# A change to a kernel

A Trainium2 kernel in Tile. Each change is traced through the code before it is run; then its result is given, and at the end why.

## The inputs

From the reference program:

~~~python
D_MODEL = 1024
BATCH = 1
SEQ = 512
DEPTH = 1
N_META = 16
EPS = 1e-6
D_HY = 512
HY_GROUPS = 8
HY_SHORT = 3
HY_EMB = 33
HY_BANDS = (HY_EMB - 1) // 2
HY_FFN = 64
HY_TARGET = 1e-2
HY_DECAY_HI = 0.3
HY_DECAY_LO = 1.5
D_RG = 1024
RG_HEADS = 8
RG_HEAD_DIM = D_RG // RG_HEADS
RG_CONV = 4
RG_C = 8.0
PEER_HEADS = 8
N_KEYS = 128
N_EXPERTS = N_KEYS * N_KEYS
D_KEY = 256
D_HALF = D_KEY // 2
PEER_TOPK = 16
PEER_CHUNK = 16
D_IN = 3 * D_HY + 2 * D_RG + 2 * D_MODEL
kernel_name = 'hybrid_hyena_rglru_peer_encoder'
~~~

The reference program's inputs, by name, type and shape:

~~~text
x: float32 [1, 512, 1024]
meta: float32 [16, 1024]
g_final: float32 [1024]
g_mix: float32 [1, 1024]
w_in: float32 [1, 1024, 5632]
b_gate: float32 [1, 2048]
hy_conv_w: float32 [1, 3, 1536]
hy_conv_b: float32 [1, 1536]
hy_w1: float32 [1, 33, 64]
hy_b1: float32 [1, 64]
hy_w2: float32 [1, 64, 64]
hy_b2: float32 [1, 64]
hy_w3: float32 [1, 64, 1024]
hy_b3: float32 [1, 1024]
hy_freq: float32 [1, 2, 64]
hy_skip: float32 [1, 512]
hy_out: float32 [1, 512, 1024]
rg_conv_w: float32 [1, 2, 4, 1024]
rg_conv_b: float32 [1, 2, 1024]
rg_gate_w: float32 [1, 2, 2, 8, 128, 128]
rg_gate_b: float32 [1, 2, 2, 1024]
rg_lambda: float32 [1, 2, 1024]
rg_out: float32 [1, 1024, 1024]
w_out: float32 [1, 1024, 1024]
g_ffn: float32 [1, 1024]
peer_wq: float32 [1, 1024, 2048]
peer_keys: float32 [1, 8, 2, 128, 128]
peer_u: float32 [1, 16384, 1024]
peer_v: float32 [1, 16384, 1024]
~~~

## The kernel

This version passes the check below. Parts that the changes do not touch are left out, as marked.

~~~python
import math
from contextlib import ExitStack
import numpy as np
import concourse.bass as bass
import concourse.tile as tile
from concourse import mybir
F32 = mybir.dt.float32
F16 = mybir.dt.float16
U32 = mybir.dt.uint32
AF = mybir.ActivationFunctionType
OP = mybir.AluOpType
AX = mybir.AxisListType
PSUM = bass.MemoryType.PSUM
DRAM = bass.MemoryType.DRAM
D = 1024
SEQ = 512
META = 16
L = SEQ + META
# ... lines 19 to 22 left out
NK = 128
TOPK = 16
MAGIC = 12582912.0
FN = 5
FC = 106
# ... lines 28 to 37 stand in the diff
S_C = 64.0
S_E = 16.0
S_Y = 4.0
S_YH = 16.0
S_HO = 1024.0
S_XC = 32.0
S_RGW = 512.0
S_YR = 16.0
S_M = 32.0
S_KEY = 512.0
S_G = 4096.0
S_P = 64.0
S_V = 128.0
VEC = {}
_o = 0
for _n, _c in (('g_mix', 8), ('g_ffn', 8), ('g_final', 8), ('b_gate', 16), ('hy_conv_w', 36), ('hy_conv_b', 12),
# ... lines 54 to 57 left out
class Kernel:
    def __init__(self, ctx, tc, a, out, dbg=None):
        self.ctx, self.tc, self.nc, self.a, self.out = ctx, tc, tc.nc, a, out
        self.dbg = dbg
        self.keep = ctx.enter_context(tc.tile_pool(name="keep", bufs=1))
        self.wp = ctx.enter_context(tc.tile_pool(name="wp", bufs=1))
# ... lines 64 to 69 left out
    def dump(self, name, ap):
        if self.dbg is not None and name in self.dbg:
            self.nc.sync.dma_start(self.dbg[name], ap)
    def split(self, hi, lo, src, s):
        self.nc.scalar.activation(hi, src, AF.Copy, scale=s)
        self.nc.vector.scalar_tensor_tensor(lo, src, s, hi, op0=OP.mult, op1=OP.subtract)
    def mm3(self, ps, lh, ll, rh, rl, first, last):
        mm = self.nc.tensor.matmul
        mm(ps, lh, rh, start=first, stop=False)
# ... lines 79 to 85 stand in the diff
            src, s, n, dst = self.jobs[self.nl]
            t = self.wp.tile([128, D], F32, name="wf", bufs=self.WF)
            self.nc.sync.dma_start(t[:, :n], src)
            self.loaded[self.nl] = t
            self.nl += 1
    def w_prep(self, upto):
        while self.nr <= min(upto, len(self.jobs) - 1):
            i = self.nr
            self.w_load(i)
            src, s, n, dst = self.jobs[i]
            t = self.loaded.pop(i)
            if dst is None:
                h = self.wp.tile([128, 2, D], F16, name="wh", bufs=self.WH)
# ... lines 99 to 101 left out
                hi, lo = dst()
                self.ready[i] = None
            self.split(hi, lo, t[:, :n], s)
            self.nr += 1
            self.w_load(i + self.WF)
# ... lines 107 to 117 stand in the diff
        nc.vector.scalar_tensor_tensor(t, ms, -0.5, y, op0=OP.mult, op1=OP.mult)
        nc.vector.tensor_tensor(t, t, y, OP.mult)
        nc.vector.scalar_tensor_tensor(y, t, 1.5, y, op0=OP.add, op1=OP.mult)
    def norm_apply(self, pool, tag, x, g, rs, dst, n):
        nc = self.nc
        prev = None
        for c in range(9):
            if c < 8:
                nt = pool.tile([128, n], F32, name="nt_" + g, tag=tag, bufs=2)
                nc.vector.scalar_tensor_tensor(nt, x(c), self.vec(g, c), rs, op0=OP.mult, op1=OP.mult)
                nc.scalar.activation(dst[:, 0, c, :], nt, AF.Copy, scale=S_N)
            if prev is not None:
                nc.vector.scalar_tensor_tensor(dst[:, 1, c - 1, :], prev, S_N, dst[:, 0, c - 1, :],
                                               op0=OP.mult, op1=OP.subtract)
            prev = nt
    def vec(self, name, i=0, n=1):
        o, c = VEC[name]
        return self.vt[:, o + i:o + i + n]
    def sin_args(self, pool, ps, bias, freq):
# ... lines 137 to 143 left out
        c2 = float(np.float32(np.round((2 * math.pi - c1) * 2 ** 21) / 2 ** 21))
        c3 = float(np.float32(2 * math.pi - c1 - c2))
# ... lines 146 to 155 left out
        ps = psum.tile([128, 2, 512], F32, name="ps_f", tag="pg")
# ... lines 157 to 162 left out
    def filter_taps(self, p, psum, w3, h2, pq, dec):
# ... lines 164 to 190 left out
        for j in range(FN):
            ps = mms(j)
            if prev is not None:
# ... lines 194 to 198 left out
    def filter_dft(self, p, psum, hy, pq, kri):
        nc, a = self.nc, self.a
        kcs = []
        def load(f):
            if f < FN:
                kc = p.tile([FC, 2, 2, FN, FC], F16, name="kc", bufs=3)
                nc.sync.dma_start(kc, a["kdft"][f])
                kcs.append(kc)
# ... lines 207 to 209 left out
        for f in range(FN):
# ... lines 211 to 219 left out
            nc.scalar.activation(kr, ps[:FC], AF.Copy, scale=1.0 / (S_K * S_C))
            kri.append(kr)
            yield
    def flush_evac(self):
        if self.evac is not None:
            f, self.evac = self.evac, None
            f()
    def proj(self, psum, full, evac, bg=()):
# ... lines 228 to 230 left out
        ps = psum.tile([128, 2, 512], F32, name="ps_p", tag="pp")
        n = self.n
        for c in range(8):
            lh, ll = w[:, 0, c * 128:(c + 1) * 128], w[:, 1, c * 128:(c + 1) * 128]
            if full:
                for x, y in ((lh, 0), (lh, 1), (ll, 0)):
                    for h in range(2):
                        nc.tensor.matmul(ps[:, h, :HL], x, n[:, y, c, h * HL:(h + 1) * HL],
                                         start=(c == 0 and x is lh and y == 0), stop=(c == 7 and x is ll))
# ... lines 240 to 245 left out
    def front(self, xt, acc):
        nc, tc, a, keep = self.nc, self.tc, self.a, self.keep
        ctx = ExitStack()
        psum = ctx.enter_context(tc.tile_pool(name="psf", bufs=2, space=PSUM))
        fr = ctx.enter_context(tc.tile_pool(name="fr", bufs=1))
        jobs = self.jobs
        w_in = a["w_in"]
        def add(src, s, n=D, dst=None):
            jobs.append((src, s, n, dst))
# ... lines 255 to 268 left out
        for i in range(4):
            def d(i=i):
                v = p3["rgw"].rearrange("p s u j -> p s (u j)")
                return v[:, 0, i * D:(i + 1) * D], v[:, 1, i * D:(i + 1) * D]
            add(a["rg_gate_w"][:, i * D:(i + 1) * D], S_RGW, D, d)
# ... lines 274 to 282 left out
        for i in range(4):
            jobs.append((a["wq"][i], S_W, D, None))
        for i in range(2):
            jobs.append((a["keys"][:, i * D:(i + 1) * D], S_KEY, D,
                         lambda i=i: (self.ksv[:, 0, i * D:(i + 1) * D], self.ksv[:, 1, i * D:(i + 1) * D])))
        for i in range(4, 16):
            jobs.append((a["wq"][i], S_W, D, None))
        self.u0 = len(jobs)
        for i in range(128):
            jobs.append((a["peer_u"][i], S_W, D, None))
        self.v0 = len(jobs)
        for i in range(128):
            jobs.append((a["peer_v"][i], S_V, D, None))
# ... lines 296 to 298 left out
        n = fr.tile([128, 2, 8, L], F16, name="n", tag="n")
        self.n = n
        y_hy = fr.tile([128, 2, 4, SEQ], F16, name="y_hy")
        p2 = ctx.enter_context(ExitStack())
        hy = p2.enter_context(tc.tile_pool(name="hy", bufs=1))
        kri = []
        pf = ctx.enter_context(ExitStack())
        fp = pf.enter_context(tc.tile_pool(name="filt", bufs=1, side="right"))
        hs = fp.tile([FFN + 1, L + 2 * FFN + 4], F32, name="hs")
        nc.sync.dma_start(hs, a["hy_small"][:, :L + 2 * FFN + 4])
        for c in range(0, 8, 2):
            nc.sync.dma_start(xt[:, c:c + 2, :], a["ht"][:, c:c + 2, :])
        nc.sync.dma_start(self.vt, a["vecs"])
# ... lines 312 to 319 stand in the diff
        h1 = fp.tile([FFN, L], F32, name="h1")
        h2 = fp.tile([FFN + 1, L], F32, name="h2")
        pq = fp.tile([FC, 2, 2, FN, D_HY], F16, name="pq")
        dec = fp.tile([FC, FN, D_HY], F32, name="dec")
# ... lines 324 to 330 left out
        with tc.tile_pool(name="nrm", bufs=1, side="right") as np_:
            pn = psum.tile([128, 2, 512], F32, name="ps_n", tag="pp")
            sq = None
            for c in range(8):
# ... lines 335 to 342 left out
                for h in range(2):
                    nc.tensor.matmul(pn[:, h, :HL], self.ones, t[:, h * HL:(h + 1) * HL], start=c == 0, stop=c == 7)
            self.w_prep(0)
            rs = np_.tile([128, L], F32, name="rs")
            self.rsqrt_mean(np_, pn, L, rs)
            next(mlp[0], None)
            next(mlp[1])
            self.norm_apply(np_, "nt", lambda c: xt[:, c, :], 'g_mix', rs, n, L)
# ... lines 351 to 354 left out
        def conv3(ps, blk, dst, lo):
# ... lines 356 to 358 left out
            nc.scalar.activation(pad[:, 1:L + 1].rearrange("p (h w) -> p h w", h=2), ps[:, :, :HL], AF.Copy,
                                 scale=1.0 / (S_N * S_W))
            m = L - lo
            nc.scalar.activation(dst, pad[:, 1 + lo:1 + lo + m], AF.Identity, scale=self.vec('hy_conv_w', 12 + blk),
                                 bias=self.vec('hy_conv_b', blk))
            for j in (0, 2):
                nc.vector.scalar_tensor_tensor(dst, pad[:, j + lo:j + lo + m], self.vec('hy_conv_w', 12 * j + blk), dst,
# ... lines 366 to 383 left out
        for _ in bg:
            pass
        for _ in dft:
            pass
        pf.close()
        rx = ctx.enter_context(tc.tile_pool(name="rx", bufs=1, side="right"))
        xctx = ctx.enter_context(ExitStack())
        x0 = xctx.enter_context(tc.tile_pool(name="x0p", bufs=1, side="right")).tile([128, 4, SEQ], F32, name="x0")
        sp = self.small_params()
        bg = self.hyena_conv(psum, hy, u, x0, kri, y_hy)
        for i in range(4):
# ... lines 395 to 401 stand in the diff
            self.proj(psum, False, ev_gelu, (bg, sp))
        self.flush_evac()
        for _ in bg:
            pass
        for _ in sp:
# ... lines 407 to 410 left out
        l3 = ctx.enter_context(tc.tile_pool(name="l3", bufs=1))
        rgw = l3.tile([128, 2, 32, 128], F16, name="rgw")
        p3["rgw"] = rgw
        y_rg = l3.tile([128, 2, 8, SEQ], F16, name="y_rg")
        with tc.tile_pool(name="ru", bufs=1, side="right") as ru:
            rgx = {}
            gts = [[], []]
            def ev_r(ps, h):
                t = ru.tile([128, L + 6], F32, name="rgx", bufs=4)
                nc.gpsimd.memset(t[:, 0:3], 0.0)
                nc.gpsimd.memset(t[:, L + 3:L + 6], 0.0)
                nc.scalar.activation(t[:, 3:L + 3].rearrange("p (h w) -> p h w", h=2), ps[:, :, :HL], AF.Copy,
                                     scale=1.0 / (S_N * S_W))
# ... lines 424 to 430 stand in the diff
            for i, (kind, o) in enumerate(seq):
                if i == 2:
                    self.w_prep(rgw_job)
                if i == 3:
                    self.wi += 4
                b = (bg,) if i and int(i * self.RGP) > int((i - 1) * self.RGP) else ()
# ... lines 437 to 441 left out
            for _ in bg:
                pass
        self.dump("yrg", y_rg)
        mp = ctx.enter_context(tc.tile_pool(name="mp", bufs=1, side="right"))
        mg = fr.tile([128, 2, 8, SEQ], F16, name="mg", tag="n")
        for i in range(8):
# ... lines 448 to 458 left out
            ma = mp.tile([128, SEQ], F32, name="ma", bufs=2)
            mb = mp.tile([128, SEQ], F32, name="mb", bufs=2)
# ... lines 461 to 466 left out
        for i in range(8):
# ... lines 468 to 473 left out
            if 2 <= i <= 6:
                nc.vector.tensor_tensor(qs, qs, sq.pop(i - 1), OP.add)
            nc.vector.scalar_tensor_tensor(acc[:, i, :], ps[:, 0, :], 1.0 / (S_M * S_W), xt[:, i, META:],
                                           op0=OP.mult, op1=OP.add)
            sq[i] = mp.tile([128, SEQ], F32, name="sq2", bufs=4)
            nc.scalar.activation(sq[i], acc[:, i, :], AF.Square)
            if i == 0:
                qs = sq.pop(0)
        pn = psum.tile([128, 2, 512], F32, name="ps_n2", tag="pg")
        for k, t in enumerate((qs, sq[6], sq[7])):
            nc.tensor.matmul(pn[:, 0, :], self.ones, t, start=k == 0, stop=k == 2)
        self.rs2 = keep.tile([128, SEQ], F32, name="rs2")
        self.rsqrt_mean(mp, pn, SEQ, self.rs2)
        self.dump("acc", acc)
        ctx.close()
    def small_params(self):
        nc, keep = self.nc, self.keep
        self.hbg = keep.tile([128, 16], F32, name="hbg")
        nc.vector.tensor_scalar(self.hbg, self.vec('b_gate', 0, 16), 0.5, None, op0=OP.mult)
        self.hrb = keep.tile([128, 32], F32, name="hrb")
        nc.vector.tensor_scalar(self.hrb, self.vec('rg_gate_b', 0, 32), 0.5, None, op0=OP.mult)
        yield
        lam = self.vec('rg_lambda', 0, 16)
        def t16(name):
            return keep.tile([128, 16], F32, name=name)
        ab, th, num, den, z, z2, s = (t16("sp%d" % i) for i in range(7))
# ... lines 500 to 502 left out
        nc.scalar.activation(th, ab, AF.Tanh, scale=1.0 / 16)
# ... lines 504 to 508 left out
        for _ in range(3):
# ... lines 510 to 529 left out
    def hyena_conv(self, psum, hy, u, x0, kri, y_hy):
        nc, tc, a = self.nc, self.tc, self.a
        with tc.tile_pool(name="hc", bufs=1, side="right") as p:
# ... lines 533 to 537 left out
            fold = []
            for i in range(4):
                f = p.tile([128, 2, HL], F32, name="fold", bufs=4)
# ... lines 541 to 544 left out
            def tr(s, j):
                pt = psum.tile([128, 2, 512], F32, name="ps_t", tag="pg")
# ... lines 547 to 574 left out
            def inv(i):
                cs = slice(i * 128, (i + 1) * 128)
# ... lines 577 to 621 left out
    def rglru(self, p, psum, rgx, gelus, rgw, y_rg):
        nc = self.nc
        units = [(h, d) for h in range(8) for d in range(2)]
        def conv(h, d):
# ... lines 626 to 628 left out
            def sh(j):
# ... lines 630 to 637 left out
        def gates(h, d, xs):
            out = []
            for g in range(2):
# ... lines 641 to 643 left out
                for wi, (w, y) in enumerate(((lh, 0), (lh, 1), (ll, 0))):
# ... lines 645 to 647 left out
                out.append(ps)
            return out
        def acts(h, d, ps):
            th = []
            for g in range(2):
                un = d * 16 + g * 8 + h
                t = p.tile([128, L], F32, name="th", bufs=3)
                nc.scalar.activation(t.rearrange("p (h w) -> p h w", h=2), ps[g][:, :, :HL], AF.Tanh,
                                     scale=0.5 / (S_XC * S_RGW), bias=self.hrb[:, un:un + 1])
                th.append(t)
            return th
        def unit(h, d, xc, th):
            dh = d * 8 + h
            av = p.tile([128, L], F32, name="av", bufs=5)
            tv = p.tile([128, L], F32, name="tv", bufs=5)
            ix = p.tile([128, L], F32, name="ix", bufs=5)
            nc.scalar.activation(av, th[0], AF.Exp, scale=self.spn[:, dh:dh + 1], bias=self.spn[:, dh:dh + 1])
            nc.scalar.activation(tv, th[0], AF.Tanh, scale=self.sp4[:, dh:dh + 1], bias=self.sp4[:, dh:dh + 1])
# ... lines 666 to 668 left out
            nc.vector.scalar_tensor_tensor(tv, a2, 1.0, tv, op0=OP.add, op1=OP.mult)
            return av, tv, ix
        def batch(h0, us):
            for n, (av, tv, ix) in enumerate(us):
                nc.scalar.activation(tv, tv, AF.Sqrt, scale=0.25)
                e = 0 if n % 2 == 0 else L - 1
                nc.gpsimd.memset(tv[:, e:e + 1], 0.5)
            out = []
            for k in range(2):
                hs = []
                for d in range(2):
                    av, tv, ix = us[2 * k + d]
                    nc.vector.tensor_tensor(ix, ix, tv, OP.mult)
                    hh = p.tile([128, L], F32, name="hh", bufs=3)
                    r = slice(None) if d == 0 else slice(L - 1, None, -1)
                    nc.vector.tensor_tensor_scan(hh[:, r], av[:, r], ix[:, r], 0.0, OP.mult, OP.add)
                    hs.append(hh)
# ... lines 686 to 692 left out
        gp, xq = {}, {}
# ... lines 694 to 696 left out
        for k in range(n + 2):
            th = acts(*units[k - 2], gp.pop(k - 2)) if k >= 2 else None
            if 1 <= k <= n:
                gp[k - 1] = gates(*units[k - 1], xq.pop(k - 1))
            if k < n:
                xq[k] = p.tile([128, 2, L], F16, name="xs", bufs=2)
                self.split(xq[k][:, 0, :], xq[k][:, 1, :], xc[k], S_XC)
            if k >= 2:
                us.append(unit(*units[k - 2], xc.pop(k - 2), th))
            if k + 1 < n:
                xc[k + 1] = conv(*units[k + 1])
            if bat is not None and next(bat, 0) == 0:
# ... lines 709 to 713 left out
        if bat is not None:
            for _ in bat:
                yield
    def pull(self, dve, act):
# ... lines 718 to 720 left out
        while min(b) > 0 and self.bgq:
            c = next(self.bgq[0], None)
            if c is None:
                self.bgq.pop(0)
# ... lines 725 to 727 left out
                d, a = c if isinstance(c, tuple) else (c, 0.0)
                b[0] -= d
                b[1] -= a
    def peer(self, acc):
# ... lines 732 to 738 stand in the diff
        ks = xp.tile([128, 2, 16, 128], F16, name="ks")
        self.ksv = ks.rearrange("p s u j -> p s (u j)")
        w0, u0, v0 = self.w0, self.u0, self.v0
        x2 = xp.tile([128, 2, 8, SEQ], F16, name="x2")
        self.x2 = x2
        sctx = ctx.enter_context(ExitStack())
        psum = sctx.enter_context(tc.tile_pool(name="pss", bufs=1, space=PSUM))
        rctx = ctx.enter_context(ExitStack())
        sp = rctx.enter_context(tc.tile_pool(name="sp", bufs=1, side="right"))
        self.norm_apply(sp, "eq", lambda c: acc[:, c, :], 'g_ffn', self.rs2, x2, SEQ)
# ... lines 749 to 755 stand in the diff
        def scores(h):
            t = qp.tile([128, 2, 4, 128], F32, name="sc", bufs=4)
            for pr in range(2):
                ps = psum.tile([128, 512], F32, name="ps_s", tag="t", bufs=2)
                hp = 2 * h + pr
                for tt in range(4):
                    ts = slice(tt * 128, (tt + 1) * 128)
                    self.mm3(ps[:, ts], q[hp][:, 0, ts], q[hp][:, 1, ts], ks[:, 0, hp, :], ks[:, 1, hp, :],
                             True, True)
                nc.scalar.activation(t[:, pr], ps.rearrange("p (a b) -> p a b", a=4), AF.Copy,
                                     scale=1.0 / (S_N * S_KEY))
            return t
        def half_topk(h, t):
            for pr in range(2):
                for tt in (3, 0, 1, 2):
                    hp = 2 * h + pr
                    self.top16(qp, t[:, pr, tt, :], tv[:, tt, hp, :], ti[:, tt, hp, :], 128)
# ... lines 773 to 775 left out
        for i in range(16):
            w = self.w_get(w0 + i + (2 if i >= 4 else 0))
            ps = psum.tile([128, 512], F32, name="ps_q", tag="s", bufs=3)
            for c in range(8):
                self.mm3(ps, w[:, 0, c * 128:(c + 1) * 128], w[:, 1, c * 128:(c + 1) * 128],
                         x2[:, 0, c, :], x2[:, 1, c, :], c == 0, c == 7)
            if i == 3:
                self.w_prep(w0 + 6)
            if i % 2 == 1 and i >= 3:
                h = i // 2 - 1
                self.bgq.append(half_topk(h, scores(h)))
            q[i] = qp.tile([128, 2, SEQ], F16, name="q", bufs=4)
            self.split(q[i][:, 0, :], q[i][:, 1, :], ps, 1.0 / S_W)
            if i >= 3:
                self.pull(3.2, 3.2)
        def last():
            yield from half_topk(7, scores(7))
            qctx.close()
# ... lines 794 to 811 stand in the diff
                nc.sync.dma_start(sin[b], sd[b])
# ... lines 813 to 826 stand in the diff
        gs = {}
        def gelu(e, ps):
            if e % 2 == 0:
                gs[0] = xp.tile([128, 2, TD], F32, name="gs", bufs=3)
            nc.scalar.activation(gs[0][:, e % 2, :], ps[:, :TD], AF.Gelu_apprx_tanh, scale=1.0 / (S_N * S_W))
            if e % 2 == 1:
                self.dq.append((sd[e // 2], gs[0]))
        prev, credit = None, 0.0
        def spill():
            while self.dq:
                nc.sync.dma_start(*self.dq.pop(0))
        for e in range(128):
# ... lines 839 to 841 left out
            for c in range(8):
                self.mm3(ps[:, :TD], w[:, 0, c * 128:(c + 1) * 128], w[:, 1, c * 128:(c + 1) * 128],
                         x2[:, 0, c, :TD], x2[:, 1, c, :TD], c == 0, c == 7)
# ... lines 845 to 849 left out
            if credit >= 1.0 and self.gidx is not None and self.gq:
# ... lines 851 to 853 left out
            if vp is None and (route not in self.bgq or e == self.ROUTED):
                while route in self.bgq:
                    self.pull(1.0, 1.0)
                spill()
                rctx.close()
                vp = ctx.enter_context(tc.tile_pool(name="vp", bufs=1, side="right"))
                e0 = e
# ... lines 861 to 877 stand in the diff
        for e in range(128 - self.VT):
            pprep(e + 2)
            w = self.w_get(v0 + e)
            pp = pt.pop(e)
            for c in range(8):
                vmm(c, w, pp, e == 0, False)
            credit += rate
# ... lines 885 to 895 stand in the diff
            wl.append((self.w_get(v0 + e), pt.pop(e)))
        fin = ctx.enter_context(tc.tile_pool(name="fin", bufs=1))
        sq, pn, qs = {}, None, None
        ones = self.ones
        for c in range(8):
            for k, (w, pp) in enumerate(wl):
                vmm(c, w, pp, False, k == self.VT - 1)
            if c == 7:
                pn = po.tile([128, SEQ], F32, name="pn", tag="ob0")
                nc.tensor.matmul(pn, ones, qs, start=True, stop=False)
                nc.tensor.matmul(pn, ones, sq[6], start=False, stop=False)
            nc.vector.scalar_tensor_tensor(acc[:, c, :], ob[c], 1.0 / (S_P * S_V), acc[:, c, :],
                                           op0=OP.mult, op1=OP.add)
            if 2 <= c <= 6:
                nc.vector.tensor_tensor(qs, qs, sq.pop(c - 1), OP.add)
            sq[c] = fin.tile([128, SEQ], F32, name="sq3", bufs=4)
            nc.scalar.activation(sq[c], acc[:, c, :], AF.Square)
# ... lines 913 to 924 stand in the diff
    ROUTED = 121
    VLAG = 4
    NA = 4
    NZ = 2
    NB = 0
    GRATE = 0.45
    LAG = 4
    GB = 4
    def gstep(self):
        self.gsteps += 1
        if next(self.gq[0], None) is None:
            self.gq.pop(0)
    def gather(self, table, j):
        r = self.xp.tile([128, D], F32, name="rows", bufs=self.GB)
# ... lines 939 to 1001 stand in the diff
        nc.vector.max(v[:, 0:8], s)
        nc.vector.match_replace(s2[:, :n], v[:, 0:8], s, -3.0e38)
# ... lines 1004 to 1010 stand in the diff
            idx = p.tile([128, 16, TOPK], F32, name="idx")
            nc.vector.tensor_copy(idx, ti[:, tt])
            idv = idx.rearrange("p (h r) k -> p h r k", r=2)
            nc.vector.tensor_scalar(idv[:, :, 0, :], idv[:, :, 0, :], 128.0, None, op0=OP.mult)
            cd = p.tile([128, 8, NCAND], F32, name="cd")
            py = p.tile([128, 8, NCAND], F32, name="py")
            tvv = tv[:, tt].rearrange("p (h r) k -> p h r k", r=2)
            yield 0.6
            for src, dst in ((tvv, cd), (idv, py)):
                o = 0
                for i0, i1, w in ((0, 1, 16), (1, 2, 8), (2, 3, 5), (3, 4, 4), (4, 5, 3), (5, 8, 2), (8, 16, 1)):
                    r = i1 - i0
                    shp = [128, 8, r, w]
                    nc.vector.tensor_tensor(dst[:, :, o:o + r * w].rearrange("p h (r w) -> p h r w", w=w),
                                            src[:, :, 0, i0:i1, None].to_broadcast(shp),
                                            src[:, :, 1, None, 0:w].to_broadcast(shp), OP.add)
# ... lines 1027 to 1030 left out
            for h in range(8):
                self.top16(p, cd[:, h, :], cv[:, h, :], ci[:, h, :], NCAND)
# ... lines 1033 to 1035 left out
            ef = p.tile([128, 128], F32, name="ef")
            efv = ef.rearrange("p (h k) -> p h k", h=8)
            for h in range(8):
                eq = p.tile([128, TOPK, NCAND], F32, name="eq", bufs=2)
                shp = [128, TOPK, NCAND]
                nc.vector.tensor_tensor(eq, cif[:, h, :, None].to_broadcast(shp),
                                        iof[:, None, :].to_broadcast(shp), OP.is_equal)
                yield 0.95
                nc.vector.tensor_tensor(eq, eq, py[:, h, None, :].to_broadcast(shp), OP.mult)
# ... lines 1045 to 1048 left out
            nc.vector.tensor_scalar(e12[:, 0, :], ef, 1.0 / 128, -63.5 / 128, op0=OP.mult, op1=OP.add)
            nc.vector.tensor_scalar(e12[:, 0, :], e12[:, 0, :], MAGIC, -MAGIC, op0=OP.add, op1=OP.add)
            nc.vector.scalar_tensor_tensor(e12[:, 1, :], e12[:, 0, :], -128.0, ef, op0=OP.mult, op1=OP.add)
# ... lines 1052 to 1054 left out
            sh = [128, 8, TOPK]
            nc.vector.tensor_tensor(t, cv, cv[:, :, 0:1].to_broadcast(sh), OP.subtract)
            nc.scalar.activation(t, t, AF.Tanh, scale=-0.5)
# ... lines 1058 to 1065 left out
            nc.vector.tensor_tensor(w, w, z[:, :, None].to_broadcast(sh), OP.mult)
            yield 2.4
            yield 0
            pt = psum.tile([128, 512], F32, name="ps_r", tag="t", bufs=2)
            nc.tensor.transpose(pt[:, 0:128], e12[:, 0, :], self.ident)
            nc.tensor.transpose(pt[:, 128:256], e12[:, 1, :], self.ident)
            nc.tensor.transpose(pt[:, 256:384], w.rearrange("p h k -> p (h k)"), self.ident)
            et = p.tile([128, 4, 128], F32, name="et", bufs=2)
            gh = p.tile([128, 128], F16, name="gh", bufs=2)
            nc.scalar.activation(et[:, 0:2, :], pt[:, 0:256].rearrange("p (a b) -> p a b", a=2), AF.Copy)
            nc.scalar.activation(gh, pt[:, 256:384], AF.Copy, scale=S_G)
            nc.vector.tensor_copy(et[:, 2, :], gh)
            nc.vector.scalar_tensor_tensor(et[:, 3, :], pt[:, 256:384], S_G, gh, op0=OP.mult, op1=OP.subtract)
            eT[tt] = et
# ... lines 1080 to 1086 stand in the diff
        pend = []
        evac = []
        late = []
        st = {}
        def flush():
            if evac:
                evac.pop(0)()
            if not pend:
                return
            b, oh = pend.pop(0)
            ps = psum.tile([128, 4, 128], F32, name="ps_gt", tag="gt", bufs=3)
            for k in range(4):
                nc.tensor.matmul(ps[:, k, :], oh[:, k, 0, :], oh[:, k, 1, :], start=True, stop=False)
                nc.tensor.matmul(ps[:, k, :], oh[:, k, 0, :], oh[:, k, 2, :], start=False, stop=True)
            def ev():
                c, o = divmod(4 * b, CH)
                if o == 0:
# ... lines 1104 to 1110 stand in the diff
            t0, n = TOK[tt]
            for b in range(n // 4):
                oh = p.tile([128, 4, 3, 128], F16, name="oh", bufs=self.LAG + 2)
                if na:
                    ab = p.tile([128, self.NA, 128], F16, name="ab", bufs=2)
                while late:
                    o2, k, b1, et2, t = late.pop(0)
                    for s in range(2):
                        nc.scalar.activation(o2[:, k, 1 + s, :], b1, AF.Copy, scale=et2[:, 2 + s, t:t + 1])
                if self.NB:
                    b1 = p.tile([128, 128], F16, name="b1", bufs=2)
                for k in range(4):
                    t = 4 * b + k
                    if k >= na:
                        nc.vector.tensor_scalar(oh[:, k, 0, :], iota, et[:, 1, t:t + 1], None, op0=OP.is_equal)
                    else:
                        nc.scalar.activation(ab[:, k, :], iota, AF.Abs, scale=-1.0, bias=et[:, 1, t:t + 1])
                    if k < self.NB:
                        nc.vector.tensor_scalar(b1, iota, et[:, 0, t:t + 1], None, op0=OP.is_equal)
                        late.append((oh, k, b1, et, t))
                        continue
                    nc.vector.scalar_tensor_tensor(oh[:, k, 1:3, :], iota[:, None, :].to_broadcast([128, 2, 128]),
                                                   et[:, 0, t:t + 1],
                                                   et[:, 2:4, t:t + 1].to_broadcast([128, 2, 128]),
                                                   op0=OP.is_equal, op1=OP.mult)
                if na:
                    nc.scalar.activation(oh[:, :na, 0, :], ab[:, :na, :], AF.Relu, scale=-1.0, bias=self.ones[:, 0:1])
                pend.append((t0 // 4 + b, oh))
# ... lines 1139 to 1142 left out
        TOK = {0: (0, 128), 1: (128, 128), 2: (256, 128), 3: (384, TD - 384)}
        def both(x, y, r):
            c = 0.0
            for v in x:
                yield v
                c += r
                while c >= 1.0 and y is not None:
                    w = next(y, None)
                    if w is None:
# ... lines 1152 to 1155 left out
            if y is not None:
                yield from y
        yield from select(3)
        yield from both(tokens(3), select(0), 2.4)
        yield from both(tokens(0), select(1), 1.0)
        yield from both(tokens(1), select(2), 1.0)
        yield from tokens(2, self.NZ)
        while late:
            o2, k, b1, et2, t = late.pop(0)
            for s in range(2):
                nc.scalar.activation(o2[:, k, 1 + s, :], b1, AF.Copy, scale=et2[:, 2 + s, t:t + 1])
        while pend or evac:
            flush()
            yield 0.1, 0.4
def build(tc, a, out, dbg=None, stop=None):
    with ExitStack() as ctx:
        k = Kernel(ctx, tc, a, out, dbg)
        ctx.enter_context(tc.manual_schedule())
        xt = k.keep.tile([128, 8, L], F32, name="xt")
        acc = xt[:, :, META:]
        k.front(xt, acc)
        if stop == "front":
            return
        k.peer(acc)
def _hl(m, s):
    m = np.asarray(m, np.float64) * s
    hi = m.astype(np.float16)
    return hi, (m - hi.astype(np.float64)).astype(np.float16)
def constants():
    c = {}
    f = np.arange(NF)
    w = np.pi * f / L
    n = np.arange(NF)
    ok = (f[None, :] <= L)
    kd = np.zeros((FC, 2, 2, FN, NF), np.float16)
    for s, fn in enumerate((np.cos, np.sin)):
        m = fn(n[:, None] * w[None, :]) * ok
        for r, v in enumerate(_hl(m, S_C)):
            kd[:, s, r] = v.reshape(FN, FC, NF).transpose(1, 0, 2)
    c["kdft"] = np.ascontiguousarray(kd.reshape(FC, 2, 2, FN, FN, FC).transpose(4, 0, 1, 2, 3, 5))
    m = np.arange(HL) + 0.5
    ud = np.zeros((EC, 2, 2, 3, NF), np.float16)
    iv = np.zeros((FC, 2, 2, FN, HL), np.float16)
    wt = np.where((f == 0) | (f == L), 1.0, 2.0) * (f <= L)
    for s, fn in enumerate((np.cos, np.sin)):
        x = fn(m[:, None] * w[None, :]) * ok
        for r, v in enumerate(_hl(x, S_C)):
            ud[:, s, r] = v.reshape(3, EC, NF).transpose(1, 0, 2)
        y = (x * wt[None, :]).T
        for r, v in enumerate(_hl(y, S_C)):
            iv[:, s, r] = v.reshape(FN, FC, HL).transpose(1, 0, 2)
    c["udft"], c["idft"] = ud, iv
    t32 = np.linspace(0.0, 1.0, L, dtype=np.float32)[:, None]
    wz = np.float32(2.0 * math.pi / L) * np.arange(L, dtype=np.float32)[:, None]
    bands = np.linspace(1e-4, 15, 16, dtype=np.float32)[None, :]
    ph = (bands * wz).astype(np.float64)
    z = np.concatenate([t32, np.cos(ph), -np.sin(ph)], axis=-1).astype(np.float32)
    zt = np.zeros((FFN + 1, L), np.float32)
    zt[:33] = z.T
    c["zt"] = zt
    deltas = np.abs(np.linspace(math.log(1e-2) / 0.3, math.log(1e-2) / 1.5, D_HY, dtype=np.float32))
    dec = np.zeros((NF, D_HY), np.float32)
# ... lines 1218 to 1228 stand in the diff
def layout(i):
    i = {k: np.asarray(v) for k, v in i.items()}
    a = {}
    h = np.concatenate([i["meta"], i["x"][0]], axis=0)
    def cols(v):
        return np.ascontiguousarray(v.reshape(-1, 128).T)
    a["ht"] = np.ascontiguousarray(h.T.reshape(8, 128, L).transpose(1, 0, 2))
    a["vecs"] = np.concatenate([cols(i[k]) for k in VEC], axis=1)
    def lhs(w):
        k, m = w.shape
# ... lines 1239 to 1248 left out
    a["peer_u"] = np.ascontiguousarray(
        i["peer_u"][0].reshape(128, 128, 8, 128).transpose(0, 3, 2, 1).reshape(128, 128, D))
    a["peer_v"] = np.ascontiguousarray(i["peer_v"][0].reshape(128, 128, D))
    a["peer_un"] = np.ascontiguousarray(i["peer_u"][0])
    def rows(v):
        return np.concatenate([v, np.zeros((FFN + 1 - v.shape[0], v.shape[1]), v.dtype)], axis=0)
    hb = np.stack([i["hy_b1"][0], i["hy_b2"][0], i["hy_freq"][0, 0], i["hy_freq"][0, 1]], axis=1)
    c = constants()
    a["hy_small"] = np.concatenate(
        [c.pop("zt"), rows(i["hy_w1"][0]), rows(i["hy_w2"][0]), rows(hb),
         np.concatenate([i["hy_w3"][0], i["hy_b3"][0][None]], axis=0)], axis=1)
    a.update(c)
    return a
def kernel(**inputs):
    import concourse.bacc as _bacc
    from concourse.bass_utils import run_bass_kernel_spmd as _run
# ... lines 1265 to 1267 left out
    for name, v in arrays.items():
        args[name] = nc.dram_tensor("in_" + name, v.shape, mybir.dt.from_np(v.dtype), kind="ExternalInput").ap()
    out = nc.dram_tensor("out_0", (D, SEQ), F32, kind="ExternalOutput").ap()
# ... lines 1271 to 1275 left out
~~~

## The check

Each version is built for the chip and then run in the instruction-level simulator with its race detector on. The run must end, and the outputs must be finite and agree with the reference within bounds. A version can fail by a data race, a semaphore race, a deadlock, NaN or inf, wrong values, a read of memory that it has not written, or a refusal by the build. The simulator fills memory that was never written with NaN and refuses most reads of bytes that still belong to an earlier tile. Tile gives a tile its slot at its first write; tiles of one tag take their slots in the order in which the code first writes them, while other ready work may be reordered; a deadlock over slots is found when the kernel is built. The race detector takes semaphore waits and drains, with what follows from them, as order. Queue order serves between TensorE's matmuls and transposes, except in the row-tile case below; on another engine it does not order a compute instruction's write after an earlier compute instruction's read, whatever the distance. It also counts as data races, when nothing orders them, two engines on one PSUM bank and 32-partition quadrant, reads included; two matmuls from different row tiles of one tiling mode into one bank and quadrant; and two Pool instructions in which different Q7 cores both read or both write the same 16 partitions, the cores being counted from each operand's start partition. A wait on an engine's compute instruction covers its earlier compute instructions. Most reads of SBUF or PSUM bytes last written under another tensor's name are refused, padding included.

## Change 1, to the kernel above

~~~diff
--- before.py
+++ after.py
@@ -28,10 +28,13 @@
 NF = FN * FC
 EC = 88
 NCAND = 50
-TG = 64
+BLK = ((64, 64), (48, 16))
+TG = sum(n for _, n in BLK)
 TD = SEQ - TG
 CH = 16
 NCH = TD // CH
+GPAD = 256
+EB = 16
 S_N = 64.0
 S_W = 2048.0
 S_K = 1024.0
@@ -79,7 +82,7 @@
         mm(ps, lh, rl, start=False, stop=False)
         mm(ps, ll, rh, start=False, stop=last)
     WF = 3
-    RGP = 0.95
+    RGP = 0.9
     WH = 4
     def w_load(self, upto):
         while self.nl <= min(upto, len(self.jobs) - 1):
@@ -107,11 +110,12 @@
     def w_get(self, i):
         self.w_prep(i + self.WH - 2)
         return self.ready.pop(i)
-    def rsqrt_mean(self, pool, ps, n, y):
+    def rsqrt_mean(self, pool, ps, n, y, ms=None, t=None):
         nc = self.nc
         halves = 2 if n > 512 else 1
-        ms = pool.tile([128, n], F32, name="ms")
-        t = pool.tile([128, n], F32, name="rt")
+        if pool is not None:
+            ms = pool.tile([128, n], F32, name="ms")
+            t = pool.tile([128, n], F32, name="rt")
         msv = ms.rearrange("p (h w) -> p h w", h=halves)
         nc.vector.tensor_scalar(msv, ps[:, :halves, :n // halves], 1.0 / D, EPS, op0=OP.mult, op1=OP.add)
         nc.scalar.activation(y, ms, AF.Abs_reciprocal_sqrt)
@@ -312,8 +316,7 @@
         self.w_load(2)
         self.ident = keep.tile([128, 128], F32, name="ident")
         nc.sync.dma_start(self.ident, a["ident"])
-        for name, shape, dt in (("iota", [128, 128], F16), ("iof", [128, NCAND], F32), ("sel", [128, 2, 128], F32),
-                                ("fold", [128, TG], F32)):
+        for name, shape, dt in (("iota", [128, 128], F16), ("iof", [128, NCAND], F32)):
             t = keep.tile(shape, dt, name=name)
             nc.gpsimd.dma_start(t, a[name])
             setattr(self, name, t)
@@ -395,7 +398,7 @@
             self.proj(psum, True, lambda ps, i=i: conv3(ps, i, x0[:, i, :], META), (bg, sp))
         gelus = []
         def ev_gelu(ps):
-            t = rx.tile([128, SEQ], F32, name="gg", bufs=8)
+            t = rx.tile([128, SEQ], F32, name="gg", bufs=10)
             nc.scalar.activation(t, ps[:, 0, :], AF.Gelu_apprx_tanh, scale=1.0 / (S_N * S_W))
             gelus.append(t)
         for i in range(8):
@@ -424,7 +427,7 @@
                 rgx[h] = t
             def ev_g(ps, o):
                 t = l3.tile([128, SEQ], F32, name="ga", bufs=8) if o < 8 else \
-                    rx.tile([128, SEQ], F32, name="gb", tag="gg", bufs=8)
+                    rx.tile([128, SEQ], F32, name="gb", tag="gg", bufs=10)
                 nc.scalar.activation(t, ps[:, 0, :], AF.Tanh, scale=0.5 / (S_N * S_W), bias=self.hbg[:, o:o + 1])
                 gts[o // 8].append(t)
             bg = self.rglru(ru, psum, rgx, gelus, rgw, y_rg)
@@ -732,7 +735,7 @@
         nc, tc, a = self.nc, self.tc, self.a
         ctx = ExitStack()
         dr = ctx.enter_context(tc.tile_pool(name="dr", bufs=1, space=DRAM))
-        gd = dr.tile([NCH, 128, 128, CH], F32, name="gd")
+        gd = dr.tile([NCH, 128, 128 * CH + GPAD], F32, name="gd")
         sd = dr.tile([64, 128, 2, TD], F32, name="sd")
         xp = ctx.enter_context(tc.tile_pool(name="xp", bufs=1))
         self.xp = xp
@@ -749,7 +752,7 @@
         self.dump("x2", x2)
         tv = xp.tile([128, 4, 16, TOPK], F32, name="tv")
         ti = xp.tile([128, 4, 16, TOPK], U32, name="ti")
-        iota, iof, sel, fold = self.iota, self.iof, self.sel, self.fold
+        iota, iof = self.iota, self.iof
         qctx = ctx.enter_context(ExitStack())
         qp = qctx.enter_context(tc.tile_pool(name="qp", bufs=1))
         self.bgq = []
@@ -794,18 +797,28 @@
             self.dump("tv", tv)
             self.dump("ti", ti)
         self.bgq.append(last())
-        route = self.routing(sp, psum, tv, ti, iota, iof, sel, gd)
+        route = self.routing(sp, psum, tv, ti, iota, iof, gd)
         self.bgq.append(route)
+        for name, shape in (("sel", [128, len(BLK), 256]), ("fold", [128, TG])):
+            t = xp.tile(shape, F32, name=name)
+            nc.gpsimd.dma_start(t, a[name])
+            setattr(self, name, t)
         self.gidx = None
         self.gsteps = 0
         self.dq = []
-        self.gq = [self.gather_u(), self.gather_v()]
+        self.gq = [self.gather_u(b) for b in range(len(BLK))] + [self.gather_v(b) for b in range(len(BLK))]
+        self.xn = {}
+        self.ob = None
         vp = None
         gin, sin, pt = {}, {}, {}
-        def gload(b):
-            if b < 16:
-                gin[b] = vp.tile([128, NCH, 8, CH], F32, name="gin", bufs=2)
-                nc.sync.dma_start(gin[b], gd[:, :, 8 * b:8 * b + 8, :].rearrange("c p e t -> p c e t"))
+        def gload(b, parts=((0, EB),)):
+            if b < 128 // EB:
+                if b not in gin:
+                    gin[b] = vp.tile([128, NCH, EB, CH], F32, name="gin", bufs=2)
+                for i, n in parts:
+                    o = CH * (EB * b + i)
+                    nc.sync.dma_start(gin[b][:, :, i:i + n, :].rearrange("p c e t -> p c (e t)"),
+                                      gd[:, :, o:o + CH * n].rearrange("c p n -> p c n"))
         def sload(b):
             if b < 64:
                 sin[b] = vp.tile([128, 2, TD], F32, name="sin", bufs=4)
@@ -813,14 +826,14 @@
         def pprep(e):
             if e >= 128:
                 return
-            if e % 8 == 0:
-                gload(e // 8 + 1)
+            if e % EB == 4:
+                gload(e // EB + 1)
             if e % 2 == 0:
                 sload(e // 2 + 3)
             f = vp.tile([128, TD], F32, name="pf", bufs=2)
             nc.vector.tensor_tensor(f.rearrange("p (c t) -> p c t", c=NCH),
                                     sin[e // 2][:, e % 2, :].rearrange("p (c t) -> p c t", c=NCH),
-                                    gin[e // 8][:, :, e % 8, :], OP.mult)
+                                    gin[e // EB][:, :, e % EB, :], OP.mult)
             pt[e] = vp.tile([128, 2, TD], F16, name="pt", bufs=4)
             nc.scalar.activation(pt[e][:, 0, :], f, AF.Copy)
             nc.vector.tensor_tensor(pt[e][:, 1, :], f, pt[e][:, 0, :], OP.subtract)
@@ -861,17 +874,19 @@
                 for b in range(3):
                     sload(b)
             elif vp is not None and e == e0 + 1:
-                gload(0)
+                gload(0, ((0, 8),))
             elif vp is not None and e == e0 + self.VLAG:
                 pprep(0)
                 pprep(1)
+                gload(0, ((8, EB - 8),))
         gelu(127, prev)
         spill()
         sctx.close()
         po = ctx.enter_context(tc.tile_pool(name="pso", bufs=1, space=PSUM))
         ob = [po.tile([128, SEQ], F32, name="ob%d" % c, tag="ob%d" % c) for c in range(8)]
+        self.ob = ob
         credit = 0.0
-        rate = (2 * TG + 5 - self.gsteps) / 118
+        rate = (2 * TG + 4 * len(BLK) - self.gsteps) / 118
         def vmm(c, w, pp, first, last):
             self.mm3(ob[c][:, :TD], w[:, 0, c * 128:(c + 1) * 128], w[:, 1, c * 128:(c + 1) * 128],
                      pp[:, 0, :], pp[:, 1, :], first, last)
@@ -885,11 +900,7 @@
             while credit >= 1.0 and self.gq:
                 self.gstep()
                 credit -= 1.0
-            if e == 120:
-                assert not self.gq
-                for c in range(8):
-                    nc.tensor.matmul(ob[c][:, TD:], self.acc2[:, c * 128:(c + 1) * 128], fold, start=False, stop=False,
-                                     skip_group_check=True)
+        assert not self.gq
         wl = []
         for e in range(128 - self.VT, 128):
             pprep(e + 2)
@@ -913,12 +924,14 @@
             if c == 0:
                 qs = sq.pop(0)
         nc.tensor.matmul(pn, ones, sq[7], start=False, stop=True)
-        rs = fin.tile([128, SEQ], F32, name="rs3")
-        self.rsqrt_mean(fin, pn[:, None, :], SEQ, rs)
+        r2 = xp.tile([128, D], F32, name="rows", bufs=self.GB)
+        r3 = xp.tile([128, D], F32, name="rows", bufs=self.GB)
+        rs = r2[:, :SEQ]
+        self.rsqrt_mean(None, pn[:, None, :], SEQ, rs, r2[:, SEQ:], r3[:, :SEQ])
         for c in range(8):
-            o = fin.tile([128, SEQ], F32, name="o", bufs=8)
-            nc.vector.scalar_tensor_tensor(o, acc[:, c, :], self.vec('g_final', c), rs, op0=OP.mult, op1=OP.mult)
-            nc.sync.dma_start(self.out[c * 128:(c + 1) * 128, :], o)
+            nc.vector.scalar_tensor_tensor(acc[:, c, :], acc[:, c, :], self.vec('g_final', c), rs,
+                                           op0=OP.mult, op1=OP.mult)
+            nc.sync.dma_start(self.out[c * 128:(c + 1) * 128, :], acc[:, c, :])
         ctx.close()
     VT = 3
     PACE = (3.8, 3.8)
@@ -939,63 +952,87 @@
         self.nc.gpsimd.indirect_dma_start(out=r, out_offset=None, in_=table,
                                           in_offset=bass.IndirectOffsetOnAxis(ap=self.gidx[:, j:j + 1], axis=0))
         return r
-    def gather_setup(self, psum, sel, ef, w):
+    def gather_setup(self, psum, ef, w):
         nc, xp = self.nc, self.xp
         self.gg2 = xp.tile([128, TG], F32, name="gg2")
         self.dots = xp.tile([128, TG], F32, name="dots")
-        self.xn = xp.tile([128, D], F32, name="xn")
-        ps = psum.tile([128, 512], F32, name="ps_gi", tag="t", bufs=2)
-        for k, src in enumerate((ef, w)):
-            for s in range(2):
-                nc.tensor.matmul(ps[:, 64 * k:64 * k + 64], sel[:, s, :], src[:, 64 * s:64 * s + 64],
-                                 start=s == 0, stop=s == 1)
-        yield 0
         gidx = xp.tile([128, TG], U32, name="gidx")
-        nc.vector.tensor_copy(gidx, ps[:, 0:64])
-        nc.vector.tensor_copy(self.gg2, ps[:, 64:128])
-        xg = xp.tile([128, 8, 2, TG], F32, name="xg", tag="acc2")
-        x2 = self.x2
-        for s in range(2):
-            nc.vector.tensor_tensor(xg[:, :, s, :], x2[:, 0, :, TD:], x2[:, 1, :, TD:], OP.add)
-            yield 0.9
+        o = 0
+        for i, (l0, n) in enumerate(BLK):
+            g = 128 // n
+            ps = psum.tile([128, 512], F32, name="ps_gi", tag="t", bufs=2)
+            for k, src in enumerate((ef, w)):
+                for s in range(g):
+                    nc.tensor.matmul(ps[:, n * k:n * k + n], self.sel[:, i, 128 - s * n:256 - s * n],
+                                     src[:, n * s:n * s + n], start=s == 0, stop=s == g - 1)
+            yield 0
+            nc.vector.tensor_copy(gidx[:, o:o + n], ps[:, 0:n])
+            nc.vector.tensor_copy(self.gg2[:, o:o + n], ps[:, n:2 * n])
+            o += n
+        for i in range(len(BLK)):
+            yield from self.gather_x(psum, i)
+        self.gidx = gidx
+    def gather_x(self, psum, i):
+        nc, xp, x2 = self.nc, self.xp, self.x2
+        l0, n = BLK[i]
+        g = 128 // n
+        cs = slice(SEQ - 128 + l0, SEQ - 128 + l0 + n)
+        xn = self.xn[i] = xp.tile([128, D], F32, name="xn%d" % i)
+        xg = xp.tile([128, 8, g, n], F32, name="xg%d" % i, tag="acc2")
+        sh = [128, 8, g, n]
+        nc.vector.tensor_tensor(xg, x2[:, 0, :, None, cs].to_broadcast(sh), x2[:, 1, :, None, cs].to_broadcast(sh),
+                                OP.add)
+        yield 1.2
         for b in range(2):
             pt = psum.tile([128, 512], F32, name="ps_xn", tag="t", bufs=2)
             for c in range(4):
                 nc.tensor.transpose(pt[:, c * 128:(c + 1) * 128], xg[:, 4 * b + c].rearrange("p s t -> p (s t)"),
                                     self.ident)
             yield 0
-            nc.scalar.activation(self.xn[:, 512 * b:512 * b + 512], pt, AF.Copy)
+            nc.scalar.activation(xn[:, 512 * b:512 * b + 512], pt, AF.Copy)
             yield 0.1, 0.7
-        self.gidx = gidx
-    def gather_u(self):
+    def gather_u(self, i):
         nc = self.nc
-        rows = [self.gather(self.a["peer_un"], j) for j in range(self.GB - 1)]
+        o = sum(n for _, n in BLK[:i])
+        n = BLK[i][1]
+        rows = [self.gather(self.a["peer_un"], o + j) for j in range(self.GB - 1)]
         yield 2.0
         junk = self.xp.tile([128, D], F32, name="junk", tag="acc2")
-        for j in range(TG):
-            if j + self.GB - 1 < TG:
-                rows.append(self.gather(self.a["peer_un"], j + self.GB - 1))
-            nc.vector.scalar_tensor_tensor(junk, rows.pop(0), 1.0, self.xn, op0=OP.mult, op1=OP.mult,
-                                           accum_out=self.dots[:, j:j + 1])
+        for j in range(n):
+            if j + self.GB - 1 < n:
+                rows.append(self.gather(self.a["peer_un"], o + j + self.GB - 1))
+            nc.vector.scalar_tensor_tensor(junk, rows.pop(0), 1.0, self.xn[i], op0=OP.mult, op1=OP.mult,
+                                           accum_out=self.dots[:, o + j:o + j + 1])
             yield 1.15
-        nc.scalar.activation(self.dots, self.dots, AF.Gelu_apprx_tanh, scale=1.0 / S_N)
-        nc.vector.tensor_tensor(self.dots, self.dots, self.gg2, OP.mult)
+        d = self.dots[:, o:o + n]
+        nc.scalar.activation(d, d, AF.Gelu_apprx_tanh, scale=1.0 / S_N)
+        nc.vector.tensor_tensor(d, d, self.gg2[:, o:o + n], OP.mult)
         yield 0.1
-    def gather_v(self):
+    def gather_v(self, i):
         nc = self.nc
-        self.acc2 = self.xp.tile([128, D], F32, name="acc2", tag="acc2")
+        o = sum(n for _, n in BLK[:i])
+        l0, n = BLK[i]
+        acc2 = self.xp.tile([128, D], F32, name="acc2", tag="acc2")
         tab = self.a["peer_v"].rearrange("e p d -> (e p) d")
-        rows = [self.gather(tab, j) for j in range(self.GB - 1)]
-        for j in range(TG):
-            if j + self.GB - 1 < TG:
-                rows.append(self.gather(tab, j + self.GB - 1))
+        rows = [self.gather(tab, o + j) for j in range(self.GB - 1)]
+        for j in range(n):
+            if j + self.GB - 1 < n:
+                rows.append(self.gather(tab, o + j + self.GB - 1))
             r = rows.pop(0)
+            d = self.dots[:, o + j:o + j + 1]
             if j == 0:
-                nc.vector.tensor_scalar(self.acc2, r, self.dots[:, 0:1], None, op0=OP.mult)
+                nc.vector.tensor_scalar(acc2, r, d, None, op0=OP.mult)
             else:
-                nc.vector.scalar_tensor_tensor(self.acc2, r, self.dots[:, j:j + 1], self.acc2,
-                                               op0=OP.mult, op1=OP.add)
+                nc.vector.scalar_tensor_tensor(acc2, r, d, acc2, op0=OP.mult, op1=OP.add)
             yield 1.15
+        while self.ob is None:
+            yield 0.0
+        yield 0.0
+        t = SEQ - 128 + l0
+        for c in range(8):
+            nc.tensor.matmul(self.ob[c][:, t:t + n], acc2[:, c * 128:(c + 1) * 128], self.fold[:, o:o + n],
+                             start=False, stop=False, skip_group_check=True)
+        yield 0.0
     def top16(self, p, s, v, ix, n):
         nc = self.nc
         s2 = p.tile([128, 128], F32, name="s2", bufs=2)
@@ -1004,7 +1041,7 @@
         nc.vector.max_index(ix[:, 0:8], v[:, 0:8], s)
         nc.vector.max(v[:, 8:16], s2[:, :n])
         nc.vector.max_index(ix[:, 8:16], v[:, 8:16], s2[:, :n])
-    def routing(self, p, psum, tv, ti, iota, iof, sel, gd):
+    def routing(self, p, psum, tv, ti, iota, iof, gd):
         nc = self.nc
         eT = {}
         def select(tt):
@@ -1080,7 +1117,7 @@
             if tt == 3:
                 yield 0.5
                 yield 0
-                yield from self.gather_setup(psum, sel, ef, w.rearrange("p h k -> p (h k)"))
+                yield from self.gather_setup(psum, ef, w.rearrange("p h k -> p (h k)"))
             if self.dbg is not None and "et" in self.dbg:
                 nc.sync.dma_start(self.dbg["et"][tt], et)
             yield 0.5
@@ -1104,7 +1141,7 @@
                     st[c] = p.tile([128, 128, CH], F32, name="stg", bufs=3)
                 nc.scalar.activation(st[c][:, :, o:o + 4].rearrange("p e t -> p t e"), ps, AF.Copy, scale=S_P / S_G)
                 if o == CH - 4:
-                    self.dq.append((gd[c].rearrange("p e t -> p (e t)"), st.pop(c).rearrange("p e t -> p (e t)")))
+                    self.dq.append((gd[c, :, :128 * CH], st.pop(c).rearrange("p e t -> p (e t)")))
             evac.append(ev)
         def tokens(tt, na=self.NA):
             et = eT[tt]
@@ -1218,11 +1255,13 @@
     dec[:L] = np.exp((-t32 * deltas).astype(np.float64))
     c["dec"] = np.ascontiguousarray(dec.reshape(FN, FC, D_HY).transpose(1, 0, 2))
     c["ident"] = np.eye(128, dtype=np.float32)
-    sel = np.zeros((128, 2, 128), np.float32)
-    sel[64 + np.arange(64), 0, np.arange(64)] = 1.0
-    sel[64 + np.arange(64), 1, 64 + np.arange(64)] = 1.0
+    sel = np.zeros((128, len(BLK), 256), np.float32)
+    fold = []
+    for i, (l0, n) in enumerate(BLK):
+        sel[l0 + np.arange(n), i, 128 + np.arange(n)] = 1.0
+        fold.append(np.tile(np.eye(n), (128 // n, 1)))
     c["sel"] = sel
-    c["fold"] = np.concatenate([np.eye(64), np.eye(64)], axis=0).astype(np.float32) * np.float32(S_P * S_V)
+    c["fold"] = np.concatenate(fold, axis=1).astype(np.float32) * np.float32(S_P * S_V)
     c["iota"] = np.broadcast_to(np.arange(128, dtype=np.float16), (128, 128)).copy()
     c["iof"] = np.broadcast_to(np.arange(NCAND, dtype=np.float32), (128, NCAND)).copy()
     return c
~~~

### Trace

1. Inventory, in diff order.
- Constants: BLK, TG=80, TD=432, NCH=27, GPAD=256, EB=16.
- RGP goes from 0.95 to 0.9.
- `rsqrt_mean` takes caller scratch.
- `sel` and `fold` leave `keep` for `xp`, with new shapes.
- Tag `gg` goes from 8 to 10 slots.
- `gd` gets padded rows. `gq` holds four generators. `xn` is a dict and `ob` is stored.
- `gload` uses 16-expert blocks, split for b=0. Its trigger becomes `e % EB == 4`.
- `rate` has a new numerator. The matmuls at e==120 move into `gather_v`.
- The tail works in `rows` slots and in place in `acc`.
- `gather_setup`, `gather_x`, `gather_u` and `gather_v` go per block. The host builds `sel` and `fold`.

2. Token cover. Block 0 is l0=64, n=64, tokens 448..511. Block 1 is l0=48, n=16, tokens 432..447. The dense path has TD=432. `TOK[3]` is (384, 48), so 12 groups of four give chunks 24, 25 and 26, and tiles 0..2 give chunks 0..23. All 27 chunks are filled.

3. RGP and `gg`. Does one pull fewer starve a slot? int(0.95i) and int(0.9i) agree to i=10; from 11 to 23 the new value is one lower. The tag gains two slots, so `gb` number k needs gelu k-2 instead of gelu k. Two units go with each head, so this easing outweighs one pull if a pull is about one unit. The `seq` list and the yields are left out. Nothing printed shows a cycle, and leftover pulls are drained by `for _ in bg`.

4. `sel` and `fold` writers. `self.routing(...)` only makes a generator. The two loads follow with no pull between, so `self.sel` exists before `gather_setup` runs. Host shapes are [128,2,256] and, from eye(64) stacked twice beside eye(16) stacked eight times, [128,80]. Both match their tiles, in float32.

5. `sel` slice. Block 0, s=1 takes columns 64..191. The one at (64+k, 128+k) lands in output row 64+k, from `src[:, 64:128]`. Block 1, s=7 takes 16..143, so row 112+k gets `src[48+k, 112:128]`. Each of the 128 rows gets its own n entries, since g*n=128. The second k's start=True clears bits, not data, and the first sum is already complete. The copy reads 0:n and n:2n, all written.

6. `gather_x`. The broadcast shape [128,8,g,n] has three free dims, legal on VectorE, with both inputs in `x2` from partition 0. `xg` is 4096 bytes for either g, as tag `acc2` needs. Transposing (s t) gives row s*n+t the token l0+t, the same row map as step 5. `xg1` takes the slot after the transposes of `xg0`, which are earlier in program order.

7. Tag `acc2` order: xg0, xg1, junk, junk, acc2(0), acc2(1). Can acc2(1) overwrite acc2(0) before its matmuls? They are issued inside `gather_v(0)` before its last yield, and `gather_v(1)` starts only after the pop. The tile release makes the new write wait on TensorE.

8. Fold matmuls and bits. The Trainium skill's PSUM page says a start matmul clears the whole 2 KiB bank's bits. If a fold matmul came before the e=0 start, it could add to stale data. `self.ob` is None throughout the u loop. In the v loop the eight `vmm(c, w, pp, e == 0, False)` calls precede any `gstep`. Columns 448..511, then 432..447, are therefore clear and are overwritten once; `vmm` touches only :432. The final read of all 512 columns is of written data.

9. Step count for `assert not self.gq`. `gather_u` has n+2 yields plus one final call: 67+19=86. `gather_v` has n+2 plus one: 86 again. The total is 172, yet the numerator is 168. Is that short? The v loop runs 125 times against a divisor of 118. With G steps done earlier, 125*(168-G)/118 must reach 172-G, which holds for G up to 100. If the u loop adds GRATE=0.45 per trip, G is at most 57, and then 117.6 credits meet 115 needed. The accumulation line is left out, but with its one-step `if` the margin looks sound.

10. `gload`. b=0 experts 0..7 load at e0+1. pprep(0) and pprep(1) read rows 0 and 1. Experts 8..15 load next, before pprep(8), and `b not in gin` keeps the same tile. pprep(4) loads block 1 before pprep(16). pprep(20) loads block 2 into block 0's slot, last read at pprep(15). pprep(116) asks for block 8, which is skipped. Block 7 reads offsets 1792..2047, never the padding. `ROUTED`=121 makes e0+4 at most 125, so the prefetch runs. `spill()` precedes e0.

11. Rows. Each `gather_u` or `gather_v` pops all its rows, so at most four are live. Indices are `o + j`, below 80. r2 and r3 are two slots, both free by then. `rs` and `ms` are disjoint halves of r2, each written before it is read.

12. Tail in place. `acc[:, c, :]` is rewritten after its Square, an ordering that Tile derives. Each DMA out follows its own slice's write, and later writes touch other slices.

13. Space at `fin`, bytes per partition.
- vp: gin 2*27648, sin 13824, pf 3456, pt 6912, total 79488.
- fin: 8192.
- wp: 12288+16384=28672.
- xp: ks 8192, x2 16384, tv and ti 8192, gs 10368, rows 16384, xn 8192, acc2 4096, sel 2048, fold 320, three small tiles 960, total 75136.
- These make 191488. Printed `keep` tiles: xt 16896, rs2 2048, ident 512, iota 256, iof 224, hbg and hrb 192, seven small 448, total 20576.
- `vt`, counting only the 136 columns whose widths are printed, adds 544: 212608 against about 208 KiB.

The `ones` tile and the rest of `vt` are in omitted lines. A 512-byte `ones` would put the sum a few hundred bytes over. The Trainium skill gives the usable size only as about 208 KiB, and the lines that set up the builder are omitted. Printed lines alone do not establish an overflow, but this stays a serious risk.

14. Weighing. No race, stale read, wrong index or slot cycle follows from the printed code. The riskiest new access is the fold matmul with start=False at a varying time; the `while self.ob is None` line, with `gstep` placed after `vmm`, closes it. The forecast is a pass, with refusal for space as the main alternative.

Verdict before the run: it passes the check (chance of passing: 62 in 100).

### Result

The version was refused by the build.

~~~text
ValueError: Not enough space for pool "qp" with 25 kb per partition, max_allocated=0 in MemoryType.SB. There was 21.03125 kb per partition left
  Pool allocated at kernel.py:757
  line 1311, in kernel: build(tc, args, out)
  line 1208, in build: with ExitStack() as ctx:
~~~

## Trying a fix

Pool "qp" needs 25 kb: four `sc` 16384, four `q` 8192, two `s2` 1024. Only 21.03125 kb, 21536 bytes, remain beside `keep`, `wp`, `xp` and `sp`, so 4064 are missing. Step 13 counted space only at `fin`. Against the old kernel, the second `xn` adds 4096, `sel` and `fold` net 1088, three small tiles 192, and `gs` gives back 384: 4992 more. The deciding line is `xn = self.xn[i] = xp.tile(...)`, since `xp` holds both tiles while `qp` is open. `gather_x` first writes them after `last()` closes `qctx`. A repair must keep them out of `xp` until then. A pool opened there does so, keeps both blocks, and can close before `fin`, where step 13 feared the same shortage.

~~~diff
--- before.py
+++ after.py
@@ -755,4 +755,5 @@
         iota, iof = self.iota, self.iof
         qctx = ctx.enter_context(ExitStack())
+        gctx = ctx.enter_context(ExitStack())
         qp = qctx.enter_context(tc.tile_pool(name="qp", bufs=1))
         self.bgq = []
@@ -795,4 +796,5 @@
             yield from half_topk(7, scores(7))
             qctx.close()
+            self.gx = gctx.enter_context(tc.tile_pool(name="gx", bufs=1))
             self.dump("tv", tv)
             self.dump("ti", ti)
@@ -906,4 +908,5 @@
             pprep(e + 2)
             wl.append((self.w_get(v0 + e), pt.pop(e)))
+        gctx.close()
         fin = ctx.enter_context(tc.tile_pool(name="fin", bufs=1))
         sq, pn, qs = {}, None, None
@@ -978,5 +981,5 @@
         g = 128 // n
         cs = slice(SEQ - 128 + l0, SEQ - 128 + l0 + n)
-        xn = self.xn[i] = xp.tile([128, D], F32, name="xn%d" % i)
+        xn = self.xn[i] = self.gx.tile([128, D], F32, name="xn%d" % i)
         xg = xp.tile([128, 8, g, n], F32, name="xg%d" % i, tag="acc2")
         sh = [128, 8, g, n]
~~~

Moving 8192 bytes leaves 29728 at `qp`, which needs 25600. `gx` then fits in the space that `qp` gave up, and `bgq` runs `last()` before `route`. With `vp`, printed tiles still fit; at `fin`, the closed `gx` offsets its 8192 bytes. The queue is empty by then, so no `xn` read follows. Remaining risks are omitted tiles, another space total, or a fault in the routed blocks that this refusal hid. A pass is more likely than not. Chance of passing: 77 in 100.

The patched version passed the check.

The run confirms that `qp` now has room and that no later pool overflows. The patched version was not run on a chip. The patch cures the fault for the check and keeps both blocks. It gives up little: `xn` may have to wait for the last uses of `qp`, and `fin` for those of `gx`. The `gctx.close()` line was not tested alone. The try says that a repair must keep the `xn` tiles out of `xp`, which is too strict: freeing 4064 bytes in any of the pools open beside `qp` would meet this refusal. `sel` and `fold` could leave `xp` too, but their loads are issued while `qp` is still open, so those loads would have to move with them.

## Why change 1 failed

The rule is plain capacity, as the build's refusal shows: pools that are open together must fit side by side in a partition, whether or not their tiles are in use yet. Before the change 26528 bytes were left for this pool, enough by 928. That margin protected these lines, and a single 4096-byte tile added to `xp` used it up.

On a chip. The build refuses this version, so no program exists and nothing reaches a chip.

The trace in hindsight. Step 13 went wrong. It opens "Space at `fin`" and sums only that moment. No step summed the earlier one, when `qp` and `sp` are both open.

Take step 13's own `xp` 75136, `wp` 28672 and `keep` 21120, and add `qp` 25600. The printed `sp` tiles are `eq` 6400, `idx` 1024, `cd` and `py` 3200, `ef` 512, `et` 4096, `gh` 512, `stg` 24576, `oh` 18432, `ab` 2048 and `s2` 1024, together 61824. The sum is 212352, a few hundred bytes under about 212,800. `e12`, whose use suggests two 128-column fp32 planes, likely adds 1024 and passes the limit.

Step 13 also set `ones` aside, though its use as a matmul's stationary operand with an fp32 moving operand implies 128 fp32 columns. With those 512 bytes its total is 213120, a few hundred bytes over about 212,800. That is likely a second overflow at `fin`, which no run tested. The patched version takes 8192 bytes out of that moment, since `gx` is closed before `fin` opens.

Step 14 therefore ranked a likely refusal as an alternative.

To carry over. When a change adds tiles to a pool that lives through several phases, sum the bytes at each phase where short-lived pools are open beside it, not only at the last one. Size omitted declarations from their printed uses.
